# A change to a kernel

A Trainium2 kernel in Tile for eight cores. Each change is traced through the code before it is run; then its result is given, and at the end why.

## The inputs

From the reference program:

~~~python
D_MODEL = 1024
BATCH = 1
SEQ = 1024
DEPTH = 2
DEC_BATCH = 1
DEC_SEQ = 512
PAST_LEN = 128
N_META = 16
HEAD_DIM = 64
BLOCK = 128
WINDOW = 128
ROPE_THETA = 10000.0
EPS = 1e-6
NEG_INF = -1e30
A_WIDTH = D_MODEL // 2
A_HEADS = A_WIDTH // HEAD_DIM
A_KV_HEADS = A_HEADS // 4
A_GROUP = A_HEADS // A_KV_HEADS
B_WIDTH = D_MODEL - A_WIDTH
B_VDIM = 2 * HEAD_DIM
B_HEADS = B_WIDTH // B_VDIM
MIX_WIDTH = A_WIDTH + B_WIDTH
A_Q = A_HEADS * HEAD_DIM
A_KV = A_KV_HEADS * HEAD_DIM
B_QK = 2 * B_HEADS * HEAD_DIM
IN_SIZES = (A_Q, A_KV, A_KV, A_WIDTH, B_QK, B_QK, B_WIDTH, B_WIDTH)
IN_WIDTH = A_Q + 2 * A_KV + A_WIDTH + 2 * B_QK + 2 * B_WIDTH
kernel_name = 'hymba_style_window_gqa_diff_attn_encoder'
_drawn_inputs = setup_float32
def setup_float32(seed: int = 0) -> dict:
    key = jax.random.key(0)
    ks = jax.random.split(key, 14)
    f32 = jnp.float32
    return {
        'x_prompt': jax.random.normal(ks[0], (BATCH, SEQ, D_MODEL), f32),
        'x_sample': jax.random.normal(ks[1], (DEC_BATCH, DEC_SEQ, D_MODEL), f32),
        'meta_tokens': jax.random.normal(ks[2], (N_META, D_MODEL), f32),
        'w_in': jax.random.normal(ks[3], (DEPTH, D_MODEL, IN_WIDTH), f32) * D_MODEL ** -0.5,
        'w_out': jax.random.normal(ks[4], (DEPTH, MIX_WIDTH, D_MODEL), f32) * MIX_WIDTH ** -0.5,
        'pre_norm_g': 1.0 + 0.02 * jax.random.normal(ks[5], (DEPTH, D_MODEL), f32),
        'post_norm_g': 1.0 + 0.02 * jax.random.normal(ks[6], (DEPTH, D_MODEL), f32),
        'sink_logits': 0.5 * jax.random.normal(ks[7], (DEPTH, A_HEADS), f32),
        'lambda_q1': 0.1 * jax.random.normal(ks[8], (DEPTH, HEAD_DIM), f32),
        'lambda_k1': 0.1 * jax.random.normal(ks[9], (DEPTH, HEAD_DIM), f32),
        'lambda_q2': 0.1 * jax.random.normal(ks[10], (DEPTH, HEAD_DIM), f32),
        'lambda_k2': 0.1 * jax.random.normal(ks[11], (DEPTH, HEAD_DIM), f32),
        'subln_g': 1.0 + 0.02 * jax.random.normal(ks[12], (DEPTH, B_VDIM), f32),
    }
def setup_float32(seed=0):
    import zlib
    import numpy as np
    out = dict(_drawn_inputs(seed))
    spreads = {}
    factors = {}
    for name, (base, spread) in spreads.items():
        noise = np.random.default_rng([zlib.crc32(name.encode()), seed]).standard_normal(out[name].shape)
        drawn = base * np.exp(spread * noise) if base else spread * noise
        out[name] = __import__('jax').numpy.asarray(drawn.astype(out[name].dtype))
    for name, factor in factors.items():
        out[name] = (out[name] * factor).astype(out[name].dtype)
    return out
def setup_inputs():
    return {k: jnp.asarray(v).astype(jnp.bfloat16) for k, v in setup_float32(0).items()}
~~~

## The kernel

This version passes the check below. Parts that the changes do not touch are left out, as marked.

~~~python
import math
import numpy as np
import ml_dtypes
import concourse.bass as bass
from concourse import mybir
F32 = mybir.dt.float32
BF = mybir.dt.bfloat16
ALU = mybir.AluOpType
ACTF = mybir.ActivationFunctionType
AX = mybir.AxisListType
NC8 = ("core_a", "core_b", "hbm")
GROUPS = [list(range(8))]
EPS = 1e-6
T = 196
# ... lines 15 to 49 left out
def kernel(tc, ins, outs):
    nc = tc.nc
    V, A, P, G = nc.vector, nc.scalar, nc.tensor, nc.gpsimd
    tab_d = nc.inline_tensor(_tables(), name="ropetab")
    cst_d = nc.inline_tensor(_consts(), name="constmat")
    FS = {"P": 128, "S": 68}
    T0 = {"P": 0, "S": 128}
    SC = 0.125
    def after(d, trig):
        tc.add_manual_dep(
            d.ins, trig.ins.name,
            mybir.DependencyInfo(mybir.DependencyClass.Sync, mybir.DependencyReason.DATA),
            reason="dma order")
    with tc.sbuf_pool(name="const", bufs=1) as cp, \
            tc.sbuf_pool(name="wts", bufs=1) as wp, \
            tc.sbuf_pool(name="act", bufs=1) as ap, \
            tc.sbuf_pool(name="dbl", bufs=2) as dp, \
            tc.psum_pool(name="ps", bufs=1) as pp:
        def big(name):
            return pp.tile([128, 2, 512], F32, name=name, tag="big", bufs=2)
        def acc(name, dt=F32):
            return pp.tile([128, 512 if dt == F32 else 1024], dt, name=name, tag="acc", bufs=3)
        def misc(name, dt=F32):
            return pp.tile([128, 512 if dt == F32 else 1024], dt, name=name, tag="misc", bufs=1)
        A.preload_act_table_set(LOADSETS)
        with tc.manual_schedule():
            xa = ap.tile([128, 1024], BF, name="xa", tag="xa")
            xb = ap.tile([68, 1024], BF, name="xb", tag="xb")
# ... lines 78 to 89 stand in the diff
            w_specs = {"kv": (512, 256), "bk": (1792, 512), "bv": (2304, 512), "aq": (0, 512), "bq": (1280, 512),
                       "ag": (768, 512), "bg": (2816, 512)}
            W = {}
            def load_w(l, nm):
                off, n = w_specs[nm]
                if nm in ("aq", "ag"):
                    W[nm[1], l] = wp.tile([128, 8, 1024], BF, name=f"w_{nm}{l}", tag=f"w_{nm}")
                if nm[1] in "qg":
                    lo = 512 * (nm[0] == "b")
                    t = W[nm[1], l][:, :, lo:lo + 512]
                else:
                    t = wp.tile([128, 8, n], BF, name=f"w_{nm}{l}", tag=f"w_{nm}")
                src = w_in[l].rearrange("(k p) c -> p k c", p=128)
                W[nm, l] = t
                return [nc.sync.dma_start(out=t[:, :, :], in_=src[:, :, off:off + n])]
            def load_wout(l):
                t = wp.tile([128, 8, 1024], BF, name=f"w_out{l}", tag="w_out")
                W["out", l] = t
                src = w_out[l].rearrange("(k p) c -> p k c", p=128)
# ... lines 109 to 117 stand in the diff
            nc.gpsimd.dma_start(out=sinkt[:], in_=ins["sink_logits"].rearrange("l o -> (l o)").partition_broadcast(128))
            lamv = cp.tile([128, 4, 128], BF, name="lamv")
            for i, nm in enumerate(("lambda_q1", "lambda_k1", "lambda_q2", "lambda_k2")):
                nc.gpsimd.dma_start(out=lamv[:, i, :], in_=ins[nm].rearrange("l d -> (l d)").partition_broadcast(128))
            pgb = cp.tile([128, 1024], BF, name="pgb")
            nc.gpsimd.dma_start(out=pgb[:], in_=ins["post_norm_g"][1].partition_broadcast(128))
            epst = cp.tile([128, 2], F32, name="epst")
            V.memset(epst[:, 0:1], EPS)
            V.memset(epst[:, 1:2], 1.0)
            vm = cp.tile([128, 2], F32, name="vm")
            V.tensor_copy(vm[:], cst[:, 640:642])
            vec = cp.tile([128, 34], F32, name="vec")
            def vectors(r0, r1):
                pv = misc(f"pvec{r0}", BF)
                n = r1 - r0
                P.transpose(pv[:, 0:n], (vrow2 if r0 else vrow)[:], ident[0:n, 0:n])
                V.tensor_copy(vec[:, r0:r1], pv[:, 0:r1 - r0])
            vectors(0, 16)
            def pre_g(l, c):
                return vec[:, 8 * l + c:8 * l + c + 1]
            def post_g(l, c):
                return vec[:, 16 + 8 * l + c:16 + 8 * l + c + 1]
# ... lines 140 to 154 left out
            PAs = {s: ap.tile([128, FS[s] // 16 if s == "P" else 4, 3, 128], BF, name=f"PA{s}") for s in "PS"}
# ... lines 156 to 160 left out
            xT, hT, sq = {}, {}, {}
            def newT(d, nm, s, l, bufs=2):
                d[s] = dp.tile([128, 8, FS[s]], BF, name=f"{nm}{s}{l}", tag=f"{nm}{s}", bufs=bufs)
                return d[s]
            for s, x, n in (("S", xb, 68), ("P", xa, 128)):
                F = FS[s]
                newT(xT, "xT", s, 0), newT(hT, "hT", s, 0), newT(sq, "sq", s, 0, 1)
                pt = acc(f"ptx{s}", BF)
# ... lines 169 to 171 left out
                g_b = vec[:, 0:8].unsqueeze(2).to_broadcast([128, 8, F])
                A.activation(sq[s][:], ptv, ACTF.Square)
                V.tensor_tensor(hT[s][:], ptv, g_b, ALU.mult)
                V.tensor_copy(xT[s][:], ptv)
            def rsqrt(out, in_, n, nparts=128, tmp=None):
                t = out if tmp is None else tmp
                A.activation(t, in_, ACTF.Ln, bias=epst[0:nparts, 0:1], scale=1.0 / n)
                A.activation(out, t, ACTF.Exp, scale=-0.5)
            sublns = cp.tile([128, 2], F32, name="sublns")
            lam_init = [0.8 - 0.6 * math.exp(-0.3 * l) for l in range(2)]
            nlam = cp.tile([128, 2], F32, name="nlam")
            es = cp.tile([128, 2], F32, name="es")
            def small_vectors():
                vectors(16, 34)
                for l in range(2):
                    V.tensor_scalar(sublns[:, l:l + 1], vec[:, 32 + l:33 + l], 1.0 - lam_init[l], None, ALU.mult)
                lprod = cp.tile([128, 2, 2, 64], F32, name="lprod")
                V.tensor_tensor(lprod[:].rearrange("p a l d -> p a (l d)"), lamv[:, 0::2, :], lamv[:, 1::2, :], ALU.mult)
                lsum = cp.tile([128, 2, 2], F32, name="lsum")
                V.tensor_reduce(lsum[:].rearrange("p a l -> p (a l)"), lprod[:].rearrange("p a l d -> p (a l) d"), AX.X, ALU.add)
                A.activation(lsum[:], lsum[:], ACTF.Exp)
                V.tensor_tensor(nlam[:], lsum[:, 1, :], lsum[:, 0, :], ALU.subtract)
                for l in range(2):
                    V.tensor_scalar(nlam[:, l:l + 1], nlam[:, l:l + 1], -lam_init[l], None, ALU.add)
# ... lines 196 to 202 stand in the diff
                    for c in range(8):
                        P.matmul(pss[:, 0:F], ones, sq[s][:, c, :], start=(c == 0), stop=(c == 7))
                    if s == "P":
                        for c in range(8):
                            P.matmul(pss[:, F:F + 1], sq[s][:, c, :], ones[:, 0:1], start=(c == 0), stop=(c == 7))
                    n = F + (s == "P")
                    r = dp.tile([128, n], F32, name=f"rstd{s}{l}", tag=f"rstd{s}", bufs=1)
                    rsqrt(r[:], pss[:, 0:n], 1024)
                    rstd[s] = r[:, 0:F]
                    rtk[s] = r[:, F:n]
                    c2 = dp.tile([128, 2, F], BF, name=f"cs{s}{l}", tag=f"cs{s}", bufs=1)
                    V.tensor_tensor(c2[:], tab[:, :, T0[s]:T0[s] + F], rstd[s].unsqueeze(1).to_broadcast([128, 2, F]), ALU.mult)
                    cs[s] = c2
                def proj(out, w, n, s):
                    F = FS[s]
                    for k in range(8):
                        for i in range(n):
                            P.matmul(out[:, i * F:(i + 1) * F], w[:, k, 128 * i:128 * i + 128], hT[s][:, k, :],
                                         start=(k == 0 and i == 0), stop=(k == 7), skip_group_check=True)
                    return out[:, 0:n * F].rearrange("p (i t) -> p i t", t=F)
                def rope(src, n, outf, s, name):
                    F = FS[s]
                    raw = dp.tile([128, 4, F], BF, name=name + "raw", tag="raw" + s)
                    A.activation(raw[:, 0:n, :], src, ACTF.Copy)
                    def fin():
                        t1 = dp.tile([128, 4, F], BF, name=name + "t1", tag="t1" + s)
                        t2 = dp.tile([128, 4, F], BF, name=name + "t2", tag="t2" + s)
                        pr = acc(f"{name}rot")
                        prv = pr[:, 0:n * F].rearrange("p (b t) -> p b t", t=F)
                        P.matmul(prv, rot, raw[:, 0:n, :], start=True, stop=True)
                        V.tensor_tensor(t1[:, 0:n, :], raw[:, 0:n, :], cs[s][:, 0, :].unsqueeze(1).to_broadcast([128, n, F]), ALU.mult)
                        V.tensor_tensor(t2[:, 0:n, :], prv, cs[s][:, 1, :].unsqueeze(1).to_broadcast([128, n, F]), ALU.mult)
                        return outf(t1, t2)
                    return fin
                sndk, sndq, sbv, sav, K, rv, rav, ra, rb = {}, {}, {}, {}, {}, {}, {}, {}, {}
                for s in "SP":
                    F = FS[s]
                    sndk[s] = dp.tile([128, 8, F], BF, name=f"sndk{s}{l}", tag=f"sndk{s}", bufs=1)
                    sndq[s] = dp.tile([128, 8, F], BF, name=f"sndq{s}{l}", tag=f"sndq{s}", bufs=1)
                    K[s] = dp.tile([128, 8, F], BF, name=f"K{s}{l}", tag=f"K{s}", bufs=1)
                    ra[s] = dp.tile([F, 8, 64], BF, name=f"ra{s}{l}", tag=f"ra{s}", bufs=1)
                    rb[s] = dp.tile([F, 8, 128], BF, name=f"rb{s}{l}", tag=f"rb{s}", bufs=1)
                F = FS["S"]
                sbv = dp.tile([128, 8, F], BF, name=f"sbv{l}", tag="sbv", bufs=1)
                sav = dp.tile([64, 8, F], BF, name=f"sav{l}", tag="sav", bufs=1)
                rbv = dp.tile([128, 8, F], BF, name=f"rbv{l}", tag="rbv", bufs=1)
                rav = dp.tile([64, 8, F], BF, name=f"rav{l}", tag="rav", bufs=1)
                rvP = dp.tile([128, 8, 194], BF, name=f"rvP{l}", tag="rvP", bufs=1)
                shared = [K["S"][:], K["P"][:], rbv[:], rav[:], rvP[:], ra["S"][:], ra["P"][:], rb["S"][:], rb["P"][:]]
                shared += [Q[h, s][64 * (h == "B"):64 * (h == "B") + 64] for h in "AB" for s in "PS"]
                with tc.collective(replica_groups=GROUPS, shared_outs=shared, sems=15 if l == 0 else 13) as cc:
                    nsem = [0]
                    def a2a(dst, src, pat="R p S f -> S p R f"):
                        sem = cc.sems[nsem[0]]
                        nsem[0] += 1
# ... lines 258 to 268 stand in the diff
                            V.tensor_tensor(akc[:], t1[:, 0, :], t2[:, 0, :], ALU.add)
                            V.tensor_copy(sndk[s][0:64, 0:4, :], akc[0:64, :].unsqueeze(1).to_broadcast([64, 4, F]))
                            V.tensor_copy(sndk[s][0:64, 4:8, :], akc[64:128, :].unsqueeze(1).to_broadcast([64, 4, F]))
                            if s == "S":
                                avc = dp.tile([128, F], BF, name=f"avc{l}", tag="avc", bufs=1)
                                V.tensor_tensor(avc[:], t[:, 1, :], rstd[s], ALU.mult)
                                V.tensor_copy(sav[:, 0:4, :], avc[0:64, :].unsqueeze(1).to_broadcast([64, 4, F]))
                                V.tensor_copy(sav[:, 4:8, :], avc[64:128, :].unsqueeze(1).to_broadcast([64, 4, F]))
# ... lines 277 to 293 stand in the diff
                                done["q" + str(h), s] = V.tensor_tensor(sndq[s][64 * h:64 * h + 64, e::2, :], t1[r], t2[r], ALU.add)
                            r = slice(64 * h, 64 * h + 64)
                            a2a(Q["AB"[h], s][r], sndq[s][r])
                        return rope(t, 4, out_q, s, f"q{h}{s}{l}")
                    def stage_v(s):
                        t = big(f"pv{s}{l}")
                        F = FS[s]
                        if s == "S":
                            tv = proj(t[:, 0, :], W["bv", l], 4, s)
                        else:
                            for k in range(8):
                                P.matmul(t[:, 1, 0:128], hT[s][:, k, :], W["kv", l][:, k, 128:256], start=(k == 0), stop=(k == 7))
                            for k in range(8):
                                P.matmul(t[:, 0, :], hT[s][:, k, :], W["bv", l][:, k, :], start=(k == 0), stop=(k == 7))
                        def fin():
                            if s == "S":
                                V.tensor_tensor(sbv[:, 0::2, :], tv, rstd[s].unsqueeze(1).to_broadcast([128, 4, F]), ALU.mult)
                                done["v", s] = V.tensor_copy(sbv[:, 1::2, :], sbv[:, 0::2, :])
                                a2a(rbv[:], sbv[:])
                                return
                            sv = sndv[:].rearrange("p (a b) f -> p a b f", b=4)
                            avt = t[:, 1, 0:128].rearrange("p (a d) -> p a d", d=64).unsqueeze(2).to_broadcast([128, 2, 4, 64])
                            A.activation(sv[:, :, :, 129:193], avt, ACTF.Copy, scale=rtk[s])
                            bvt = t[:, 0, :].rearrange("p (a d) -> p a d", d=128)
                            V.tensor_scalar(sndv[:, 0::2, 0:128], bvt, rtk[s], None, ALU.mult)
                            done["v", s] = V.tensor_copy(sndv[:, 1::2, 0:128], sndv[:, 0::2, 0:128])
                            a2a(rvP[:], sndv[:])
                        return fin
                    gate = {}
                    def stage_gate(s, h):
# ... lines 324 to 348 stand in the diff
                            for i in range(n):
                                c = slice(128 * (j0 + i), 128 * (j0 + i) + 128)
                                P.transpose(ptv[:, i, 0:128], rvx[:, c], ident)
                                P.transpose(ptv[:, i, 128:192], rax[:, c], ident[0:64, 0:64])
                            if j0 == 0:
                                A.activation(VBs[:, 0:4, 0:128], ptv[:, :, 0:128], ACTF.Copy)
                                V.tensor_copy(VAs[:, 0:4, 0:64], ptv[:, :, 128:192])
                            else:
                                for i in range(2):
                                    V.tensor_scalar(VBs[:, 4 + i, 0:128], ptv[:, 0, 0:128], vm[:, i:i + 1], None, ALU.mult)
                                    V.tensor_scalar(VAs[:, 4 + i, 0:64], ptv[:, 0, 128:192], vm[:, i:i + 1], None, ALU.mult)
                    NB = {"P": 8, "S": 4}
                    def ksrc(s, j):
                        if j == NB[s]:
                            return Kx[:, 512:640]
                        return K["P"][:, j, :] if s == "P" else Kx[:, 128 * j:128 * j + 128]
                    def vsrc(h, s, j):
                        t = VAs if h == "A" else VBs
                        if j == NB[s]:
                            return t[:, 4 + (s == "S"), :]
                        if s == "S":
                            return t[:, j, :]
                        return rvP[:, j, 129:194] if h == "A" else rvP[:, j, 0:129]
# ... lines 372 to 386 left out
                    def send_o(s, half):
                        dst = (ra if half == "A" else rb)[s]
                        return a2a(dst[0:128 if s == "P" else 64], so[half, s][:])
                    def steps_A(s):
                        nb = NB[s]
                        ro = 0 if s == "P" else 8
                        so["A", s] = dp.tile([128 if s == "P" else 64, 8, 64], BF, name=f"soA{s}{l}", tag=f"soA{s}", bufs=1)
# ... lines 394 to 470 left out
                    def pipeline(steps, extra={}):
                        for i in range(len(steps) + 2):
                            if i < len(steps):
                                steps[i][0]()
                            if i in extra:
                                extra[i]()
                            if i >= 2:
                                steps[i - 2][1]()
                    def step_metas():
                        groups = []
                        def scores():
                            ms = misc("ms")
                            col = 0
                            for h, w in (("B", 129), ("A", 65)):
                                for s in "PS":
                                    c0 = 64 + 2 * (s == "S")
# ... lines 487 to 517 left out
                    og = {}
                    ow = {}
                    def owner_diff(s):
                        n = FS[s] if (l == 0 or s == "P") else 64
                        b = rb[s]
                        dd = dp.tile([128, 4, 128], F32, name=f"dd{l}{s}", tag="dd", bufs=1)
                        V.scalar_tensor_tensor(dd[0:n], b[0:n, 1::2, :], nlam[0:n, l:l + 1], b[0:n, 0::2, :], ALU.mult, ALU.add)
                        dsq = dp.tile([128, 4, 128], F32, name=f"dsq{l}{s}", tag="dsq", bufs=1)
                        A.activation(dsq[0:n], dd[0:n], ACTF.Square)
                        dss = dp.tile([128, 4], F32, name=f"dss{l}{s}", tag="dss")
                        V.tensor_reduce(dss[0:n], dsq[0:n], AX.X, ALU.add)
                        rsqrt(dss[0:n], dss[0:n], 128, n)
                        dn = dp.tile([128, 4, 128], BF, name=f"dn{l}{s}", tag="dn")
                        V.tensor_tensor(dn[0:n], dd[0:n], dss[0:n].unsqueeze(2).to_broadcast([n, 4, 128]), ALU.mult)
                        ow[s] = dn
                    def owner_T(s):
                        n = FS[s] if (l == 0 or s == "P") else 64
                        og[s] = dp.tile([128, 8, FS[s]], BF, name=f"og{s}{l}", tag=f"og{s}", bufs=1)
                        pt = misc(f"pt{s}{l}", BF)
                        ptv = pt[:].rearrange("p (c t) -> p c t", t=128)
                        a2 = ra[s][0:n].rearrange("p r d -> p (r d)")
                        for c in range(4):
                            P.transpose(ptv[:, c, 0:n], a2[:, 128 * c:128 * c + 128], ident[0:n, 0:n])
                        for c in range(4):
                            P.transpose(ptv[:, 4 + c, 0:n], ow[s][0:n, c, :], ident[0:n, 0:n])
# ... lines 543 to 585 stand in the diff
                        ys[s] = ap.tile([n, 1024], BF, name="y" + s)
                        t = big(f"py{s}")
                        for k in range(8):
                            for h in range(2):
                                P.matmul(t[0:n, h, :], og[s][:, k, 0:n], wo[:, k, 512 * h:512 * h + 512], start=(k == 0), stop=(k == 7))
                        jk = dp.tile([128, 1024], BF, name=f"jk{s}", tag="pb", bufs=3)
                        yss = dp.tile([128, 1], F32, name=f"yss{s}", tag="yss")
                        tv = t[0:n].rearrange("p a b -> p (a b)")
                        A.activation(jk[0:n], tv, ACTF.Square, accum_out=yss[0:n])
                        rsqrt(yss[0:n], yss[0:n], 1024, n)
# ... lines 596 to 609 stand in the diff
                        def go():
                            g = f(*args)
# ... lines 612 to 647 stand in the diff
                        fP = out0("P")
                    else:
                        prenorm("S")
# ... lines 651 to 669 stand in the diff
            with tc.collective(replica_groups=GROUPS, shared_outs=[ea[:], eb[:]], sems=2) as cc:
                inc = cc.remote_dma_broadcast_einops(eb[:], ys["S"][:], remote_sem=cc.sems[1], repeat="R p f -> S p R f")
                cc.wait_inc(cc.sems[1], inc, acquire=[eb[:]])
                inc = cc.remote_dma_broadcast_einops(ea[:], ys["P"][:], remote_sem=cc.sems[0], repeat="R p f -> S p R f")
                cc.wait_inc(cc.sems[0], inc, acquire=[ea[:]])
            nc.scalar.dma_start(out=outs[1][0].rearrange("(r p) d -> p r d", p=64), in_=eb[:])
            nc.sync.dma_start(out=outs[0][0].rearrange("(r p) d -> p r d", p=128), in_=ea[:])
~~~

## The check

Each version is built for the chip and then run in the instruction-level simulator with its race detector on. The run must end, and the outputs must be finite and agree with the reference within bounds. A version can fail by a data race, a semaphore race, a deadlock, NaN or inf, wrong values, a read of memory that it has not written, or a refusal by the build. The simulator fills memory that was never written with NaN and refuses most reads of bytes that still belong to an earlier tile. Tile gives a tile its slot at its first write; tiles of one tag take their slots in the order in which the code first writes them, while other ready work may be reordered; a deadlock over slots is found when the kernel is built.

## Change 1, to the kernel above

~~~diff
--- before.py
+++ after.py
@@ -78,12 +78,15 @@
             cst = cp.tile([128, 642], BF, name="cst")
             vrow = cp.tile([16, 128], BF, name="vrow")
             vrow2 = cp.tile([18, 128], BF, name="vrow2")
-            nc.scalar.dma_start(out=vrow[:], in_=ins["pre_norm_g"].rearrange("l (c p) -> (l c) p", p=128))
+            pid = nc.scalar.partition_id()
+            tab = cp.tile([128, 2, T], F32, name="tab")
+            nc.scalar.dma_start(out=tab[:], in_=tab_d[bass.ds(pid, 1), :, :, :].rearrange("o p a t -> (o p) a t"))
             nc.sync.dma_start(out=xb[0:64, :], in_=ins["x_sample"][0])
-            nc.scalar.dma_start(out=cst[:], in_=cst_d[:, :])
+            nc.sync.dma_start(out=cst[:], in_=cst_d[:, :])
+            nc.sync.dma_start(out=xa[:], in_=ins["x_prompt"][0])
             nc.gpsimd.dma_start(out=xb[64:66, :], in_=ins["meta_tokens"][:, :])
             nc.gpsimd.dma_start(out=xb[66:68, :], in_=ins["meta_tokens"][:, :])
-            nc.sync.dma_start(out=xa[:], in_=ins["x_prompt"][0])
+            nc.gpsimd.dma_start(out=vrow[:], in_=ins["pre_norm_g"].rearrange("l (c p) -> (l c) p", p=128))
             masks = cst[:, 384:640].rearrange("p (d t) -> p d t", t=128)
             ident, rot, ones = cst[:, 0:128], cst[:, 128:256], cst[:, 256:384]
             w_in, w_out = ins["w_in"], ins["w_out"]
@@ -109,9 +112,6 @@
                 return [nc.sync.dma_start(out=t[:, :, 512 * h:512 * h + 512], in_=src[:, :, 512 * h:512 * h + 512]) for h in range(2)]
             for nm in ("kv", "bk", "aq", "bq", "bv"):
                 load_w(0, nm)
-            pid = nc.scalar.partition_id()
-            tab = cp.tile([128, 2, T], F32, name="tab")
-            nc.scalar.dma_start(out=tab[:], in_=tab_d[bass.ds(pid, 1), :, :, :].rearrange("o p a t -> (o p) a t"))
             nc.gpsimd.dma_start(out=vrow2[0:16, :], in_=ins["post_norm_g"].rearrange("l (c p) -> (l c) p", p=128))
             nc.gpsimd.dma_start(out=vrow2[16:18, :], in_=ins["subln_g"][:, :])
             sinkt = cp.tile([128, 2], BF, name="sinkt")
@@ -196,7 +196,7 @@
                 A.activation(es[:], sinkt[:], ACTF.Exp)
             for l in range(2):
                 if l == 0:
-                    rstd, cs, rtk = {}, {}, {}
+                    rstd, cs, rtk, ys = {}, {}, {}, {}
                 def prenorm(s, l=l):
                     F = FS[s]
                     pss = misc(f"pss{s}{l}")
@@ -258,11 +258,9 @@
                         inc = cc.remote_dma_broadcast_einops(dst, src, remote_sem=sem, rearrange=pat)
                         cc.wait_inc(sem, inc, acquire=[dst])
                         return cc.last_trigger
-                    tk = {}
                     done = {}
                     def stage_kv(s):
-                        tk[s] = big(f"pk{s}{l}")
-                        t = proj(tk[s][:, 0, :], W["kv", l], 2 if s == "S" else 1, s)
+                        t = proj(big(f"pkv{s}{l}")[:, 0, :], W["kv", l], 2 if s == "S" else 1, s)
                         F = FS[s]
                         def out_ak(t1, t2):
                             akc = dp.tile([128, F], BF, name=f"akc{s}{l}", tag=f"akc{s}", bufs=1)
@@ -277,17 +275,15 @@
                                 a2a(rav[:], sav[:])
                         return rope(t[:, 0:1, :], 1, out_ak, s, f"ak{s}{l}")
                     def stage_bk(s):
-                        t = proj(tk[s][:, 1, :], W["bk", l], 4, s)
+                        t = proj(big(f"pbk{s}{l}")[:, 0, :], W["bk", l], 4, s)
                         def out_bk(t1, t2):
                             V.tensor_tensor(sndk[s][64:128, 0::2, :], t1[0:64], t2[0:64], ALU.add)
                             done["k", s] = V.tensor_tensor(sndk[s][64:128, 1::2, :], t1[64:128], t2[64:128], ALU.add)
                             a2a(K[s][:], sndk[s][:])
                         return rope(t, 4, out_bk, s, f"bk{s}{l}")
                     def stage_q(s, h):
-                        if h == 0:
-                            tk[s] = big(f"pq{s}{l}")
                         nm = "aq" if h == 0 else "bq"
-                        t = proj(tk[s][:, h, :], W[nm, l], 4, s)
+                        t = proj(big(f"pq{h}{s}{l}")[:, 0, :], W[nm, l], 4, s)
                         def out_q(t1, t2):
                             for e in range(2):
                                 r = slice(64 * e, 64 * e + 64)
@@ -324,25 +320,30 @@
                         F = FS[s]
                         if h == 0:
                             gate[s] = dp.tile([128, 8, F], BF, name=f"gate{s}{l}", tag=f"gate{s}", bufs=1)
-                            tk["g" + s] = big(f"pg{s}{l}")
-                        t = proj(tk["g" + s][:, h, :], W["ag" if h == 0 else "bg", l], 4, s)
+                        t = proj(big(f"pg{h}{s}{l}")[:, 0, :], W["ag" if h == 0 else "bg", l], 4, s)
                         F = FS[s]
-                        z = dp.tile([128, 4, F], BF, name=f"z{s}{l}{h}", tag="z" + s)
-                        e = dp.tile([128, 4, F], F32, name=f"e{s}{l}{h}", tag="e" + s, bufs=1)
-                        V.tensor_tensor(z[:], t, rstd[s].unsqueeze(1).to_broadcast([128, 4, F]), ALU.mult)
-                        V.tensor_scalar(e[:], z[:], -40.0, None, ALU.max)
-                        A.activation(e[:], e[:], ACTF.Exp, scale=-1.0)
-                        A.activation(e[:], e[:], ACTF.Ln, bias=epst[:, 1:2])
-                        sg = dp.tile([128, 4, F], BF, name=f"sg{s}{l}{h}", tag="sg" + s)
-                        A.activation(sg[:], e[:], ACTF.Exp, scale=-1.0)
-                        return lambda: V.tensor_tensor(gate[s][:, 4 * h:4 * h + 4, :], sg[:], z[:], ALU.mult)
+                        def fin():
+                            z = dp.tile([128, 4, F], BF, name=f"z{s}{l}{h}", tag="z" + s)
+                            e = dp.tile([128, 4, F], F32, name=f"e{s}{l}{h}", tag="e" + s, bufs=1)
+                            V.tensor_tensor(z[:], t, rstd[s].unsqueeze(1).to_broadcast([128, 4, F]), ALU.mult)
+                            V.tensor_scalar(e[:], z[:], -40.0, None, ALU.max)
+                            A.activation(e[:], e[:], ACTF.Exp, scale=-1.0)
+                            A.activation(e[:], e[:], ACTF.Ln, bias=epst[:, 1:2])
+                            sg = dp.tile([128, 4, F], BF, name=f"sg{s}{l}{h}", tag="sg" + s)
+                            A.activation(sg[:], e[:], ACTF.Exp, scale=-1.0)
+                            def fin2():
+                                V.tensor_tensor(gate[s][:, 4 * h:4 * h + 4, :], sg[:], z[:], ALU.mult)
+                            return fin2
+                        return fin
                     Kx = ap.tile([128, 640], BF, name=f"Kx{l}", tag="Kx")
                     rvx = ap.tile([128, 640], BF, name=f"rvx{l}", tag="rvx")
                     rax = ap.tile([64, 640], BF, name=f"rax{l}", tag="rax")
+                    def unpack(dst, src, n):
+                        V.tensor_copy(dst[:, 0:512].rearrange("p (r t) -> p r t", t=64), src[0:n, :, 0:64])
+                        V.tensor_copy(dst[:, 512:640].rearrange("p (r t) -> p r t", t=16), src[0:n, :, 52:68])
                     def operands_S():
-                        for dst, src, n in ((Kx, K["S"], 128), (rax, rav, 64), (rvx, rbv, 128)):
-                            V.tensor_copy(dst[:, 0:512].rearrange("p (r t) -> p r t", t=64), src[0:n, :, 0:64])
-                            V.tensor_copy(dst[:, 512:640].rearrange("p (r t) -> p r t", t=16), src[0:n, :, 52:68])
+                        unpack(rax, rav, 64)
+                        unpack(rvx, rbv, 128)
                         for j0, n in ((0, 4), (4, 1)):
                             pt = acc(f"pvt{l}{j0}", BF)
                             ptv = pt[:].rearrange("p (c t) -> p c t", t=256)
@@ -543,43 +544,45 @@
                         V.tensor_tensor(og[s][:, 0:4, 0:n], ptv[:, 0:4, 0:n], gate[s][:, 0:4, 0:n], ALU.mult)
                         V.scalar_tensor_tensor(og[s][:, 4:8, 0:n], ptv[:, 4:8, 0:n], sublns[:, l:l + 1], gate[s][:, 4:8, 0:n], ALU.mult, ALU.mult)
                     def out0(s):
-                        F = FS[s]
-                        wo = W["out", 0]
-                        t = big(f"po{s}")
-                        tv = t[:, :, 0:4 * F].rearrange("p a (b t) -> p a b t", t=F)
-                        sq2 = dp.tile([128, 8, F], BF, name=f"sqo{s}", tag=f"sq{s}", bufs=1)
-                        pog = dp.tile([128, 8, F], BF, name=f"pog{s}", tag=f"pog{s}", bufs=1)
-                        for c in range(8):
-                            for k in range(8):
-                                P.matmul(tv[:, c // 4, c % 4, :], wo[:, k, 128 * c:128 * c + 128], og[s][:, k, :], start=(k == 0), stop=(k == 7))
-                            A.activation(pog[:, c, :], tv[:, c // 4, c % 4, :], ACTF.Copy, scale=post_g(0, c))
-                            if c % 2:
-                                A.activation(sq2[:, c - 1:c + 1, :], tv[:, c // 4, c % 4 - 1:c % 4 + 1, :], ACTF.Square)
-                        xo, x1 = xT[s], newT(xT, "xT", s, 1)
-                        def fin1():
-                            pso = misc(f"pso{s}")
+                        F = FS[s] if l == 0 else 64
+                        wo = W["out", l]
+                        sq2 = dp.tile([128, 8, F], BF, name=f"sqo{s}{l}", tag=f"sq{s}", bufs=1)
+                        pog = dp.tile([128, 8, F], BF, name=f"pog{s}{l}", tag=f"pog{s}", bufs=1)
+                        for c0 in range(0, 8, 2):
+                            t = acc(f"po{s}{l}{c0}")
+                            tv = t[:, 0:2 * F].rearrange("p (b t) -> p b t", t=F)
+                            for c in range(c0, c0 + 2):
+                                for k in range(8):
+                                    P.matmul(tv[:, c - c0, :], wo[:, k, 128 * c:128 * c + 128], og[s][:, k, 0:F], start=(k == 0), stop=(k == 7))
+                            A.activation(sq2[:, c0:c0 + 2, :], tv, ACTF.Square)
+                            for c in range(c0, c0 + 2):
+                                A.activation(pog[:, c, :], tv[:, c - c0, :], ACTF.Copy, scale=post_g(l, c))
+                        def fin1(l=l):
+                            pso = misc(f"pso{s}{l}")
                             for c in range(8):
                                 P.matmul(pso[:, 0:F], ones, sq2[:, c, :], start=(c == 0), stop=(c == 7))
-                            rs2f = dp.tile([128, F], F32, name=f"rs2f{s}", tag=f"rs2f{s}", bufs=1)
-                            rs2 = dp.tile([128, F], BF, name=f"rs2{s}", tag=f"rs2{s}", bufs=1)
+                            rs2f = dp.tile([128, F], F32, name=f"rs2f{s}{l}", tag=f"rs2f{s}", bufs=1)
+                            rs2 = dp.tile([128, F], BF, name=f"rs2{s}{l}", tag=f"rs2{s}", bufs=1)
                             rsqrt(rs2[:], pso[:, 0:F], 1024, tmp=rs2f[:])
-                            newT(hT, "hT", s, 1), newT(sq, "sq", s, 1, 1)
+                            xo, x1 = xT[s], newT(xT, "xT", s, l + 1)
+                            if l == 0:
+                                newT(hT, "hT", s, 1), newT(sq, "sq", s, 1, 1)
                             for h in range(2):
                                 cs4 = slice(4 * h, 4 * h + 4)
                                 V.tensor_tensor(pog[:, cs4, :], pog[:, cs4, :], rs2[:].unsqueeze(1).to_broadcast([128, 4, F]), ALU.mult)
-                                V.tensor_tensor(x1[:, cs4, :], pog[:, cs4, :], xo[:, cs4, :], ALU.add)
-                                A.activation(sq[s][:, cs4, :], x1[:, cs4, :], ACTF.Square)
-                                for c in range(4 * h, 4 * h + 4):
-                                    V.tensor_scalar(hT[s][:, c, :], x1[:, c, :], pre_g(1, c), None, ALU.mult)
+                                V.tensor_tensor(x1[:, cs4, 0:F], pog[:, cs4, :], xo[:, cs4, 0:F], ALU.add)
+                                if l == 0:
+                                    A.activation(sq[s][:, cs4, :], x1[:, cs4, :], ACTF.Square)
+                                    for c in range(4 * h, 4 * h + 4):
+                                        V.tensor_scalar(hT[s][:, c, :], x1[:, c, :], pre_g(1, c), None, ALU.mult)
                         return fin1
-                    x1s, ys = {}, {}
-                    def x1_tokens(s):
+                    x1s = {}
+                    def to_tokens(dst, s):
                         n = 128 if s == "P" else 64
-                        x1s[s] = ap.tile([n, 1024], BF, name="x1" + s, tag="xa" if s == "P" else "xb")
                         pt = acc("x1t" + s, BF)
                         for c in range(8):
                             P.transpose(pt[0:n, 128 * c:128 * c + 128], xT[s][:, c, 0:n], ident)
-                        A.activation(x1s[s][:], pt[0:n, :], ACTF.Copy)
+                        A.activation(dst[:], pt[0:n, :], ACTF.Copy)
                     def out1(s):
                         n = 128 if s == "P" else 64
                         wo = W["out", 1]
@@ -596,14 +599,11 @@
                         yn = dp.tile([128, 1024], BF, name=f"yn{s}", tag="yn", bufs=1)
                         V.scalar_tensor_tensor(yn[0:n], tv, yss[0:n], pgb[0:n], ALU.mult, ALU.mult)
                         V.tensor_tensor(ys[s][:], yn[0:n], x1s[s][:], ALU.add)
-                    def run(items, flush=True):
-                        pend = None
-                        for it in items:
-                            f = it()
-                            if pend:
-                                pend()
-                            pend = f
-                        pend()
+                    def run(items):
+                        pend = []
+                        for it in list(items) + [None] * 3:
+                            new = [it()] if it else []
+                            pend = [f for f in [g() for g in pend] if callable(f)] + new
                     def k_(f, *a):
                         return lambda: f(*a)
                     def with_loads(f, args, key, *loads):
@@ -612,36 +612,39 @@
                             def h():
                                 r = g()
                                 for nm in loads:
-                                    for d in (load_wout(0) if nm == "out" else load_w(l, nm)):
+                                    for d in (load_wout(l) if nm == "out" else load_w(l, nm)):
                                         after(d, done[key])
                                 return r
                             return h
                         return go
+                    def smalls():
+                        g = stage_q("S", 1)
+                        def h():
+                            r = g()
+                            small_vectors()
+                            return r
+                        return h
                     attn = steps_A("S") + steps_B("S")
                     if l == 0:
                         prenorm("S"), prenorm("P")
                         run([k_(stage_kv, "S"), k_(stage_kv, "P"), k_(stage_bk, "S"),
                              with_loads(stage_bk, ("P",), ("k", "P"), "ag"), k_(stage_q, "S", 0),
-                             with_loads(stage_q, ("P", 0), ("q0", "P"), "bg"), k_(stage_q, "S", 1), k_(stage_q, "P", 1),
+                             with_loads(stage_q, ("P", 0), ("q0", "P"), "bg"), smalls, k_(stage_q, "P", 1),
                              k_(stage_v, "S"), with_loads(stage_v, ("P",), ("v", "P"), "out"),
-                             k_(stage_gate, "S", 0), k_(stage_gate, "P", 0), k_(stage_gate, "S", 1)])
-                        small_vectors()
+                             k_(stage_gate, "S", 0), k_(stage_gate, "P", 0)])
                         def loads1():
                             for nm in ("kv", "bk", "aq"):
                                 after(load_w(1, nm)[0], done["oB", "S"])
-                        def loads2():
-                            for nm in ("bq", "bv"):
-                                after(load_w(1, nm)[0], done["oB", "P"])
-                        operands_S()
+                        unpack(Kx, K["S"], 128)
                         attn += steps_A("P") + step_metas() + steps_B("P")
-                        pipeline(attn, {13: loads1, 21: lambda: owner_diff("S")})
-                        loads2()
-                        g = stage_gate("P", 1)
-                        owner_T("S")
+                        pipeline(attn, {1: operands_S, 10: loads1, 21: lambda: owner_diff("S")})
+                        for nm in ("bq", "bv"):
+                            after(load_w(1, nm)[0], done["oB", "P"])
+                        run([k_(stage_gate, "S", 1), k_(stage_gate, "P", 1)])
                         for nm in ("ag", "bg"):
                             load_w(1, nm)
+                        owner_T("S")
                         fS = out0("S")
-                        g()
                         owner_diff("P")
                         fS()
                         owner_T("P")
@@ -651,19 +654,21 @@
                         fP()
                         run([k_(stage_kv, "S"), k_(stage_bk, "S"), k_(stage_q, "S", 0), k_(stage_q, "S", 1), k_(stage_v, "S")])
                         prenorm("P")
-                        run([k_(stage_kv, "P"), k_(stage_bk, "P"), k_(stage_q, "P", 0), k_(stage_q, "P", 1), k_(stage_v, "P"),
-                             k_(stage_gate, "S", 0), k_(stage_gate, "S", 1)])
-                        for d in load_wout(1):
-                            after(d, done["v", "P"])
-                        x1_tokens("S"), x1_tokens("P")
-                        operands_S()
+                        run([k_(stage_kv, "P"), k_(stage_bk, "P"), k_(stage_q, "P", 0), k_(stage_q, "P", 1),
+                             with_loads(stage_v, ("P",), ("v", "P"), "out"), k_(stage_gate, "S", 0), k_(stage_gate, "S", 1)])
+                        x1s["P"] = ap.tile([128, 1024], BF, name="x1P", tag="xa")
+                        to_tokens(x1s["P"], "P")
+                        unpack(Kx, K["S"], 128)
                         attn += steps_A("P") + steps_B("P")
-                        pipeline(attn, {19: lambda: owner_diff("S")})
+                        pipeline(attn, {1: operands_S, 19: lambda: owner_diff("S")})
                         run([k_(stage_gate, "P", 0), k_(stage_gate, "P", 1)])
                         owner_T("S")
-                        out1("S")
+                        fS = out0("S")
                         owner_diff("P")
+                        fS()
                         owner_T("P")
+                        ys["S"] = ap.tile([64, 1024], BF, name="yS", tag="xb")
+                        to_tokens(ys["S"], "S")
                         out1("P")
             ea = wp.tile([128, 8, 1024], BF, name="ea", tag="w_aq")
             eb = wp.tile([64, 8, 1024], BF, name="eb", tag="w_ag")
~~~

### Trace

1. The diff, in order.
- Startup: `pid` and `tab` move up; `cst` goes to the sync queue and `vrow` to gpsimd.
- `ys` becomes one dict made at `l == 0`.
- `tk` goes; each `proj` takes its own `big` tile (tag "big", 2 slots of 2 banks) and uses index 0.
- `stage_gate` becomes three stages: projection, `fin`, `fin2`.
- `operands_S` is split: `unpack(Kx, ...)` runs before the pipeline, the rest at step 1.
- `out0` serves both layers, with four `acc` tiles (3 slots) in place of one `big`; `xT` is renewed inside `fin1`.
- `x1_tokens` becomes `to_tokens`; `ys["S"]` takes tag "xb".
- `run` is rewritten; `smalls` added; `loads1` moves from 13 to 10; gate S1 moves behind the layer-0 pipeline; `load_wout(1)` goes through `with_loads`.

2. Startup. `tab` is written by the scalar-queue DMA before `c2` reads it in `prenorm`; `pid` is defined in the line before its use. `vrow` is written by gpsimd and read by `vectors(0, 16)`. All are tracked tiles, so the consumers wait for the DMA whatever its queue. Nothing here relies on queue order, which would not be a completion order.

3. `run` by hand, layer 0. Trip 0: `pkvS` takes big slot 0 and `pend` is empty. Trip 1: `pkvP` takes slot 1, then `fin` of kv S runs and reads `t[:, 1, :]` of slot 0 for `avc`. Trip 2: `pbkS` wants a slot, and slot 0's last reader was issued in trip 1. In general tile i needs one of the two slots released, and tile i-2's `fin` was issued in trip i-1. Middle: v S, v P, gate S0. Gate S0 reuses v S's slot, and v S's `fin` came in v P's trip. Last: gate P0 needs v P's slot, whose `fin` ran in gate S0's trip. The tail `[None] * 3` gives gate P0 its `fin` and then `fin2`. No PE instruction waits for a reader issued later, so there is no slot cycle.

4. Does `callable(f)` lose or misread a return? `out_ak`, `out_bk` and `out_q` return nothing; `stage_v`'s `fin` returns None; only the gate returns `fin2`. `with_loads` and `smalls` hand back `r`. Each callback runs once.

5. Gate temporaries. `e` has one buffer per sequence; its last reader is the `sg` activation in the same `fin`. `z` and `sg` have two buffers and are read in the next trip. `rstd[s]` is looked up late, inside `fin`, but every `run` is flushed before the next `prenorm` replaces it.

6. PSUM banks: big 2×2, acc 3, misc 1 make 8, unchanged. `proj` for n=4, F=128 writes 512 fp32, one bank; for F=68, 272. It has one `start` at `k == 0 and i == 0`. By the Trainium skill's PSUM page a first matmul clears the bits of its whole bank, and later columns with clear bits overwrite; so one start per bank serves all four column groups.

7. `out0` by hand, c0=0. Column 0 runs k=0..7, then column 1 starts with `start=True` in the same bank. That clears column 0's bits, but its sum is complete and the data stays. Both ACT reads follow all 16 matmuls of the tile. c0=2 and 4 take the other slots; c0=6 returns to the first, released by its `pog` copies. 2·128·4 bytes is 1 KiB, inside a bank.

8. Late binding: `fP` made at l=0 is called at l=1. `fin1(l=l)` freezes l=0, and `F`, `sq2`, `pog` belong to that call, so `newT(xT, "xT", s, l + 1)` and the `l == 0` branch are correct. `xo, x1 = xT[s], newT(...)` evaluates the old tile first. Between `out0` and `fin1`, `xT["P"]` stays the layer-0 tile, which is what `xo` needs.

9. `out0("S")` at l=1: F=64. `owner_T` fills `og` for n=64, and the matmuls read `0:F`. `x1[:, cs4, 0:F]` writes 64 of 68 columns; `to_tokens` transposes `xT[s][:, c, 0:n]` with n=64. Are unwritten columns 64 to 67 read? No printed line reads them. The third `xTS` tile takes the slot of `xTS0`, last read by the layer-0 add. `post_g(1, c)` is `vec[:, 24 + c]`, filled by `vectors(16, 34)` from row 8+c of `vrow2`, the layer-1 weight.

10. Is the layer-1 S result the same quantity? `sq2` squares the unscaled product, `ones` sums it over partitions, `pog*rs2 + xo` adds the residual. That is the old `yn + x1s`, transposed, with bfloat16 roundings like those layer 0 already uses. No term is missing.

11. Token tiles. `x1s["P"]` reuses "xa" and `ys["S"]` reuses "xb"; both inputs were last read by the opening transposes. `ys["S"]` is written after `fS()`, `ys["P"]` by `out1("P")`, and both live in the dict the final broadcast reads. `out1("P")` reads `x1s["P"]`, written before the pipeline. No pool gains a large tile.

12. `operands_S` at step 1. Steps 0 and 1 issue their first halves with `Kx`, already unpacked by the line before. The first second half, `steps[0][1]`, runs at i=2, after `VAs` and `VBs` are written at i=1. Do first halves read V operands or hold `acc` slots? Lines 394 to 470 are left out; the split into two halves fits scores first. Each `pvt` tile is drained right after its transposes.

13. `loads1` at 10 uses `done["oB", "S"]`, which must exist by then. The extra runs before `steps[8][1]`, so second halves 0 to 7 have run. Four steps each for `steps_A("S")` and `steps_B("S")` would end exactly at 7. `NB` gives S four blocks and its `PA` tile is 4 long, which agrees; the lengths themselves are left out, so no finding can be made. A longer list would raise a KeyError at build.

14. Weights. `load_w(1, "ag")` comes after `run([gate S1, gate P1])`, so the single `w_ag` slot is free of layer-0 readers. `load_wout(l)` at l=1 comes after `out0("P")` of layer 0 and depends on `done["v", "P"]`, set by the `g()` just before. `aq` at step 10 follows all layer-0 `stage_q` matmuls.

15. `smalls` writes `sublns`, `nlam` and `es` while the projections still run. Their printed readers, `owner_diff` and `owner_T`, come later. `pvec16` takes the one misc slot after `pssP`, whose readers were issued in `prenorm`.

16. Semaphores. Printed `a2a` calls in the stages: 1 av, 2 k, 4 q, 2 v; with 4 `send_o` that is 13, matching `sems=13`; layer 0's further 2 lie in omitted lines. The gate and `unpack` issue no `a2a`, and each `a2a` takes the next entry of `cc.sems`, so within one collective no semaphore is reused.

17. Weighing. No printed line shows a fault. The riskiest new access is the layer-1 S path through `out0`, closed by `0:F` with F=64 on both writer and reader. The remaining doubt is the unseen step count behind `loads1` at 10. The forecast is a pass.

Verdict before the run: it passes the check (chance of passing: 83 in 100).

### Result

The version passed the check.

## Why change 1 passed

A near version deadlocked:

~~~text
concourse.bass_interp.DeadlockException: Deadlock detected!
Tile sqoP0_1383 (needed by I-1402, InstActivation from kernel.py::557) is waiting for a slot of tag 'sqP' of pool 'dbl' (bufs=1); all of that tag's slots are held by sqP0_200.
Tile poP06_1445 (needed by I-1446, InstMatmult from kernel.py::556) is waiting for a slot of tag 'acc' of pool 'ps' (bufs=3); all of that tag's slots are held by poP00_1385, poP02_1405, poP04_1425.
If the tiles on a line above must be live at the same time, raise bufs= for their tag or give some of them another tag.
[cut]
~~~

From that version to this one:

~~~diff
--- before.py
+++ after.py
@@ -558,5 +558,5 @@
                             for c in range(c0, c0 + 2):
                                 A.activation(pog[:, c, :], tv[:, c - c0, :], ACTF.Copy, scale=post_g(l, c))
-                        def fin1():
+                        def fin1(l=l):
                             pso = misc(f"pso{s}{l}")
                             for c in range(8):
~~~

The place most likely to break is `fP = out0("P")`: it is made at `l == 0`, but `fP()` is called in the next trip, at `l == 1`. Python looks up a free loop variable when the closure runs, so the deciding rule comes from the code. `def fin1(l=l)` keeps 0, so `if l == 0` renews `hT["P"]` and `sq["P"]`, and the layer-1 `prenorm("P")` reads the new tile.

The near version differs only in `def fin1()`. There `l` is 1 in `fP()`, the branch is skipped and `sq["P"]` stays the layer-0 tile, `sqP0_200`. The following `prenorm("P")` reads it again, so it cannot be released before then. But tag "sqP" has `bufs=1`, and `out0("P")`, earlier in the code, needs that slot for `sq2`. The message says exactly this: `sqoP0_1383` waits, with `sqP0_200` holding. With the Square activation stuck, the `acc` tiles behind it are not drained, and `poP06_1445` waits for `poP00_1385`, `poP02_1405` and `poP04_1425`. The message names the holder only; that the late reader is `prenorm("P")` follows from the printed code, whose `pss` matmuls read `sq[s][:, c, :]` and which is called after `fP()`.

`fS()` runs in its own trip, so it is not exposed. The earlier kernel had a plain `fin1()` too, protected by the constants in `newT(sq, "sq", s, 1, 1)` and `pre_g(1, c)` and by having no branch on `l`.

On a chip. No chip run of this version is shown, and a pass in the simulator leaves that open.

The trace in hindsight. The forecast was right. Step 8 decided it: it saw that `fP` is made at l=0 and called at l=1, and closed it with `fin1(l=l)`. It did not follow what the missing default would do, namely leave `sq["P"]` live past `sq2` in a one-slot tag. Steps 2 and 12 each say "the line before" where one line stands between: `tab = cp.tile(...)` between `pid` and its use, and `attn += ...` between `unpack(Kx, ...)` and `pipeline`. Step 7's "Both ACT reads" are three instructions per tile, one Square and two Copies. The other numbers of steps 3, 7 and 16 recount correctly: 12 items in the layer-0 list, 1 KiB per `acc` tile at F=128, 9 printed stage sends. Step 12 on first halves, step 13 on step lengths, step 11 on the opening transposes and step 16 on four `send_o` calls rested on left-out lines or a guess. The pass settles that `done["oB", "S"]` exists when `loads1` runs at 10, and that moving `operands_S` to step 1 is safe in the simulator.

To carry over. When a deferred closure gains a use of a loop variable, check at which trip it is called; if a skipped branch leaves an old tile in use, look for an earlier request for that tile's single slot.
